# A change to a kernel

A Trainium2 kernel in raw Bass. Each change is traced through the code before it is run; then its result is given, and at the end why.

## The inputs

From the reference program:

~~~python
D_MODEL = 1024
BATCH = 1
SEQ = 1024
DEPTH = 2
DEC_BATCH = 8
DEC_SEQ = 4
PAST_LEN = 2048
PAGE_SIZE = 128
N_PAIRS = DEPTH // 2
N_META = 16
H_A = 4
DK_A = 128
DV_A = 128
H_B = 4
DK_B = 128
DV_B = 128
H_C = 4
DC = 64
H_D = 4
DH_D = 128
H_I = 4
D_IDX = 64
TOPK_MAX = 256
D_FF = 2816
CONV_W = 3
ROPE_THETA = 500000.0
ROT_FRAC = 4
CHUNK = 64
QBLK = 128
EPS = 1e-6
REC_COLS = (H_A * DK_A, H_A * DK_A, H_A * DV_A, H_A * DV_A, H_B * DK_B, H_B * DK_B, H_B * DV_B, H_B * DV_B, 2 * H_B)
ATT_COLS = (H_C * 2 * DC, H_C * 2 * DC, H_C * 2 * DC, H_D * DH_D, DH_D, DH_D, H_I * D_IDX, D_IDX, H_I)
REC_OUT = H_A * DV_A + H_B * DV_B
ATT_OUT = H_C * 2 * DC + H_D * DH_D
kernel_name = 'hybrid_hgrn2_mlstm_diffattn_dsa_step'
~~~

The reference program's inputs, by name, type and shape:

~~~text
x_prompt: float32 [1, 1024, 1024]
x_sample: float32 [8, 4, 1024]
state_hgrn: float32 [1, 8, 4, 128, 128]
state_mlstm_C: float32 [1, 8, 4, 128, 128]
state_mlstm_n: float32 [1, 8, 4, 128]
state_mlstm_m: float32 [1, 8, 4]
state_ffn_conv: float32 [2, 8, 2, 2816]
cache_diff_k: float32 [1, 160, 128, 4, 128]
cache_diff_v: float32 [1, 160, 128, 4, 128]
cache_dsa_k: float32 [1, 160, 128, 128]
cache_dsa_v: float32 [1, 160, 128, 128]
cache_idx_k: float32 [1, 160, 128, 64]
page_table: int32 [8, 16]
meta_tokens: float32 [16, 1024]
norm_gains: float32 [2, 4, 1024]
w_in_rec: float32 [1, 1024, 4104]
b_gates_rec: float32 [1, 2, 4]
lb_logits: float32 [2, 512]
g_norm_hgrn: float32 [1, 128]
g_norm_mlstm: float32 [1, 128]
w_out_rec: float32 [1, 1024, 1024]
w_in_att: float32 [1, 1024, 2628]
diff_lambda: float32 [1, 4, 64]
g_norm_diff: float32 [1, 128]
w_out_att: float32 [1, 1024, 1024]
w_ffn_up: float32 [2, 1024, 5632]
ffn_conv_w: float32 [2, 3, 2816]
ffn_conv_b: float32 [2, 2816]
w_ffn_down: float32 [2, 2816, 1024]
~~~

## The kernel

This version passes the check below. Parts that the changes do not touch are left out, as marked.

~~~python
import math
from contextlib import ExitStack
import numpy as np
import concourse.bass as bass
from concourse import mybir
P = 128
F32 = mybir.dt.float32
F32R = mybir.dt.float32r
U32 = mybir.dt.uint32
I32 = mybir.dt.int32
ACT = mybir.ActivationFunctionType
ALU = mybir.AluOpType
AX = mybir.AxisListType
D = 1024
KD = D // P
# ... lines 16 to 19 left out
T = TP + TS
NT = (T + P - 1) // P
LAST = T - (NT - 1) * P
PTAIL = TP - (NT - 1) * P
CH = [(0, 384), (384, 384), (768, T - 768)]
H = 4
DFF = 2816
NF = DFF // P
PAST, PAGE = 2048, 128
NPG = PAST // PAGE
TOPK = 256
DC = 64
EPS = 1e-6
NEG = -1e30
PICKED = -3e38
def rows_of(m):
    return P if m < NT - 1 else LAST
def products(pe, out, lhs, rhs, first, last):
    pe.matmul(out, lhs[0], rhs[0], start=first, stop=False)
    pe.matmul(out, lhs[0], rhs[1], start=False, stop=False)
    return pe.matmul(out, lhs[1], rhs[0], start=False, stop=last)
def clear_semaphores(nc, handles):
    with nc.Block() as block:
        @block.gpsimd
        def _(pool):
# ... lines 45 to 53 stand in the diff
            return ctx.enter_context(nc.sbuf_tensor(f"{tag}_{name}", shape, dt))
        used = []
        def sem(name):
# ... lines 57 to 79 stand in the diff
        ysq_done = sem("ysq_done")
# ... lines 81 to 87 stand in the diff
        xrs_done = sem("xrs_done")
        xn_done = sem("xn_done")
        turned = sem("turned")
        h_done = sem("h_done")
# ... lines 92 to 216 stand in the diff
            def link(ins):
# ... lines 218 to 263 stand in the diff
def level_width(level):
    b = 64 >> level
    return (NT - 1) * P if b >= 16 else (TP if b >= 4 else T)
def gate_rows(nc, const, h_t, w_gates, b_gates, m0, lb_logits, rows, cols, lb, one_lb, m_out):
    ident = const["ident"]
    with ExitStack() as ctx:
        def sb(name, shape, dt=F32):
            return ctx.enter_context(nc.sbuf_tensor(f"g_{name}", shape, dt))
        used = []
        def sem(name):
            used.append(ctx.enter_context(nc.semaphore(f"g_{name}")))
            return used[-1]
        wg = sb("wg", [P, KD, 2 * H])
        bg = sb("bg", [P, 2 * H])
        m0s = sb("m0s", [H, DB])
        lg = sb("lg", [P, 2, H])
        lgx = sb("lgx", [P, 6, H])
        gc = sb("gc", [P, NT, 2 * H])
        ta = sb("ta", [P, NT, H])
# ... lines 283 to 292 left out
        ps_g = ctx.enter_context(nc.psum_tensor("g_psg", [P, NT, 2 * H], F32))
        ps_r = ctx.enter_context(nc.psum_tensor("g_psr", [H, 2, 3, 512], F32))
        ps_c = ctx.enter_context(nc.psum_tensor("g_psc", [P, NT, 3, H], F32))
# ... lines 296 to 299 left out
        cols_out, lb_sub, lb_exp, chain_s, stored, achain = (
            sem(x) for x in ("cols_out", "lb_sub", "lb_exp", "chain", "stored", "achain"))
        reset = const["reset"]
        ctx.callback(clear_semaphores, nc, used)
        block = ctx.enter_context(nc.Block())
        @block.sync
        def _(sp):
            for dst, src in ((wg[:], w_gates), (bg[:], b_gates.partition_broadcast(P)), (m0s[:], m0), (lg[:], lb_logits)):
                sp.dma_start(dst, src).then_inc(loaded, 16)
            sp.wait_ge(cols_ready, 1)
            with nc.allow_non_contiguous_dma(reason="36 stabilisers"):
                sp.dma_start(m_out[:, 0:1], mr[:, TP - 1:TP]).then_inc(stored, 16)
                sp.dma_start(m_out[:, 1:1 + DB], mr[:, TP + DT - 1:T:DT]).then_inc(stored, 16)
            sp.wait_ge(stored, 32)
# ... lines 314 to 335 left out
        def _(act):
            act.wait_ge(lb_sub, 1)
            nc.scalar.activation(lgx[:, 1:3, :], lg[:], ACT.Exp).then_inc(lb_exp, 1)
            act.wait_ge(abs_done, 1)
            nc.scalar.activation(te[:], ta[:], ACT.Exp, scale=-1.0).then_inc(achain, 1)
            act.wait_ge(achain, 1)
            nc.scalar.activation(ta[:], te[:], ACT.Ln, bias=1.0).then_inc(ln_done, 1)
            act.wait_ge(expo_ready, 1)
            nc.scalar.activation(rows[:, 1, :], mp[:], ACT.Exp).then_inc(rows_exp, 1)
            act.wait_ge(cols_ready, 2)
            nc.scalar.activation(cs[:, 1, :], cs[:, 1, :], ACT.Exp).then_inc(achain, 1)
            nc.scalar.activation(cs[:, 2, :], mr[:], ACT.Exp, scale=-1.0).then_inc(achain, 1)
            act.wait_ge(achain, 3)
            nc.scalar.activation(te[:, 0, 0:1], ta[:, 0, 0:1], ACT.Copy).then_inc(rows_exp, 1)
        @block.vector
        def _(dve):
            n = [0]
            def link(ins):
                n[0] += 1
                ins.then_inc(chain_s, 1)
                dve.wait_ge(chain_s, n[0])
            dve.wait_ge(loaded, 64)
            link(nc.vector.tensor_tensor(lgx[:, 0, :], lg[:, 0, :], lg[:, 1, :], ALU.max))
            nc.vector.tensor_tensor(lg[:], lg[:], lgx[:, 0, :].unsqueeze(1).to_broadcast([P, 2, H]), ALU.subtract).then_inc(lb_sub, 1)
# ... lines 360 to 372 left out
            nc.vector.scalar_tensor_tensor(out=lfc[:], in0=f, scalar=0.0, in1=ta[:], op0=ALU.min, op1=ALU.subtract).then_inc(lf_done, 1)
# ... lines 374 to 386 left out
            nc.vector.tensor_tensor(rows[:, 0, :], br[:], mr[:], ALU.subtract).then_inc(cols_ready, 1)
# ... lines 388 to 395 left out
            nc.vector.tensor_tensor(mp[:], mp[:], rows[:, 0, :], ALU.add).then_inc(expo_ready, 1)
# ... lines 397 to 404 left out
            nc.vector.tensor_tensor(cs[:, 1, TP:T].rearrange("h (b t) -> h b t", t=DT),
                                    cs[:, 0, TP:T].rearrange("h (b t) -> h b t", t=DT),
                                    ra[:, TP + DT - 1:T:DT].unsqueeze(2).to_broadcast([H, DB, DT]), ALU.add).then_inc(cols_ready, 1)
# ... lines 408 to 411 left out
def recurrent_mixers(nc, const, h_t, mix_t, w_units, states_a, states_b, rows, cols, lb, one_lb,
                     g_norms, new_a, new_b):
    ident = const["ident"]
    with ExitStack() as ctx:
        def sb(name, shape, dt=F32):
            return ctx.enter_context(nc.sbuf_tensor(f"r_{name}", shape, dt))
        def psum(name, shape):
            return ctx.enter_context(nc.psum_tensor(f"r_{name}", shape, F32))
        used = []
        def sem(name):
            used.append(ctx.enter_context(nc.semaphore(f"r_{name}")))
            return used[-1]
        E = P + 1
        w_sb = sb("w", [P, 2, KD, 2 * P])
# ... lines 426 to 440 left out
        sq = sb("sq", [P, NT, P])
# ... lines 442 to 448 left out
        ps_t = psum("pst", [P, 4, P])
        ps_u = psum("psu", [P, 512])
        ps_o = psum("pso", [P, 512])
        w_in = [sem("w_in0"), sem("w_in1")]
# ... lines 453 to 466 left out
        block = ctx.enter_context(nc.Block())
        NG = 15
# ... lines 469 to 499 left out
        def _(pe):
            def project(u, i):
# ... lines 502 to 506 left out
                for k in range(KD):
                    if i < 6:
                        t0, tw = CH[i % 3]
# ... lines 510 to 539 left out
            def spread_rows(h, c):
                t0, tw = CH[c]
# ... lines 542 to 647 left out
        def _(act):
            n = [0]
            def link(ins):
                n[0] += 1
                ins.then_inc(achain, 1)
                act.wait_ge(achain, n[0])
            scale = float(P) ** -0.5
            def evacuate(u, i):
# ... lines 656 to 659 left out
                if i < 6:
                    t0, tw = CH[i % 3]
                    dst = (q_t if i < 3 else k_t)[:, u % 2, t0:t0 + tw]
# ... lines 663 to 673 left out
            for u in range(NU):
# ... lines 675 to 684 left out
                for i in range(NG):
# ... lines 686 to 699 left out
                    else:
                        if 1 <= i <= 3:
                            t0, tw = CH[i - 1]
# ... lines 703 to 712 left out
                    if i == 10:
                        for gi, (m0, nn) in enumerate(groups):
# ... lines 715 to 718 left out
                            else:
                                for j in range(nn):
                                    e = nc.scalar.activation(kh[0:r, m0 + j, :], ps_t[0:r, j, :], ACT.Copy,
                                                             scale=cols[0:r, m0 + j, 1, h:h + 1])
# ... lines 723 to 746 left out
        def _(dve):
            n = [0]
            def link(ins):
                n[0] += 1
                ins.then_inc(dchain, 1)
                dve.wait_ge(dchain, n[0])
# ... lines 753 to 795 left out
            for u in range(NU):
# ... lines 797 to 800 left out
                gain = gno[:, 0 if u < H else 1, :].unsqueeze(1).to_broadcast([P, NT, P])
# ... lines 802 to 874 left out
                for gi, (i0, nn) in enumerate(UG):
                    dve.wait_ge(u_done, len(UG) * u + gi + 1)
                    for i in range(i0, i0 + nn):
                        src = s_pr[:, i, 0:e] if i < NT else s_in[:, i - NT, 0:e]
                        dst = s_pr[:, i + 1, 0:e] if i < NT else s_new[:, i - NT, 0:e]
# ... lines 880 to 906 left out
def ffn_up(nc, tag, h2, a_t, w_up, conv, conv_state, conv_out):
    with ExitStack() as ctx:
        def sb(name, shape, dt=F32):
            return ctx.enter_context(nc.sbuf_tensor(f"{tag}_{name}", shape, dt))
        used = []
        def sem(name):
            used.append(ctx.enter_context(nc.semaphore(f"{tag}_{name}")))
            return used[-1]
        w_sb = sb("w", [P, KD, P])
        w2 = sb("w2", [P, 2, 2, KD, P], F32R)
# ... lines 917 to 924 left out
        w_in = sem("w_in")
# ... lines 926 to 937 left out
        stored = sem("stored")
        ctx.callback(clear_semaphores, nc, used)
        block = ctx.enter_context(nc.Block())
        @block.sync
        def _(sp):
            sp.dma_start(w_sb[:], w_up[0:P, :]).then_inc(w_in, 16)
            sp.dma_start(cw[:], conv).then_inc(c_in, 16)
            sp.dma_start(cst[:], conv_state).then_inc(c_in, 16)
            with sp.Fori(1, 2 * NF) as u:
                sp.wait_ge(split_done, u)
                sp.dma_start(w_sb[:], w_up[bass.ds(u * P, P), :]).then_inc(w_in, 16)
            sp.wait_ge(kept, 2 * NF)
            sp.dma_start(conv_out, ost[:]).then_inc(stored, 16)
            sp.wait_ge(stored, 16)
# ... lines 952 to 1063 left out
def att_project(nc, const, h_t, w_att, w_att_i, qc_t, kc_t, v_c, qd_t, kd_t, v_d, qi_t, ki_t, w_i, outs):
    ident = const["ident"]
    rope = const["rope"]
    with ExitStack() as ctx:
        def sb(name, shape):
            return ctx.enter_context(nc.sbuf_tensor(f"p_{name}", shape, F32))
        used = []
        def sem(name):
            used.append(ctx.enter_context(nc.semaphore(f"p_{name}")))
            return used[-1]
        NR, NP_ = 4, 4
        w_sb = sb("w", [P, 2, KD, 512])
# ... lines 1076 to 1080 left out
        ps_t = ctx.enter_context(nc.psum_tensor("p_pst", [P, 4, 4, P], F32))
        w_in = [sem("w_in0"), sem("w_in1")]
        wi_in = sem("wi_in")
        prod, taken, chain, rotated, turned, placed, done_v = (
            sem(x) for x in ("prod", "taken", "chain", "rotated", "turned", "placed", "done_v"))
        stored = [sem(f"stored{i}") for i in range(NR)]
        ctx.callback(clear_semaphores, nc, used)
        block = ctx.enter_context(nc.Block())
# ... lines 1089 to 1093 left out
        def stores(g, m):
            r = rows_of(m)
            rr = slice(m * P, m * P + r)
            return {1: [(kc_o[rr, :], 0, 512)], 2: [(vc_o[rr, :], 0, 512)],
                    4: [(kd_o[rr, :], 0, P), (vd_o[rr, :], P, 2 * P)], 5: [(ki_o[rr, :], 0, 64)]}.get(g, [])
# ... lines 1099 to 1129 left out
            def turn(n):
                g, m = items[n]
                if not turns[g]:
                    return
                r = rows_of(m)
                t = turn_no[n]
                pe.wait_ge(rotated, n + 1)
                if t >= 4:
                    pe.wait_ge(placed, t - 3)
                c0s = {4: [0, 256, 384], 5: [0]}.get(g, [0, 128, 256, 384])
                for i, c0 in enumerate(c0s):
                    x = pe.transpose(ps_t[:, t % 4, i, 0:r], row[0:r, n % NR, c0:c0 + P], ident[0:r, 0:r])
                x.then_inc(turned, 1)
# ... lines 1143 to 1197 left out
            def link(ins):
                cnt[0] += 1
                ins.then_inc(chain, 1)
                dve.wait_ge(chain, cnt[0])
# ... lines 1202 to 1228 left out
def prompt_attention(nc, const, qc_t, kc_t, v_c, qd_t, kd_t, v_d, qi_t, ki_t, w_i, o_t, neg_lam, diff_lambda, g_diff):
    ident, neg = const["ident"], const["neg_future"]
    with ExitStack() as ctx:
        def sb(name, shape):
            return ctx.enter_context(nc.sbuf_tensor(f"a_{name}", shape, F32))
        used = []
        def sem(name):
            used.append(ctx.enter_context(nc.semaphore(f"a_{name}")))
            return used[-1]
# ... lines 1238 to 1245 left out
        stat = sb("stat", [P, 4, 8])
# ... lines 1247 to 1251 left out
        ps_t = ctx.enter_context(nc.psum_tensor("a_pst", [P, 2, 4, P], F32))
# ... lines 1253 to 1256 left out
        mixed, turned, placed, o_done, o_read, osq_done, ovar, ostd, normed = (
            sem(x) for x in ("mixed", "turned", "placed", "o_done", "o_read", "osq_done", "ovar", "ostd", "normed"))
        ctx.callback(clear_semaphores, nc, used)
        block = ctx.enter_context(nc.Block())
# ... lines 1261 to 1301 left out
        def _(sp):
            sp.dma_start(lamp[:], diff_lambda.partition_broadcast(P)).then_inc(loaded, 16)
            sp.dma_start(gd[:], g_diff.partition_broadcast(P)).then_inc(loaded, 16)
            sp.wait_ge(loaded, 32)
# ... lines 1306 to 1388 left out
        def _(act):
            cnt = [0]
            def link(ins):
                cnt[0] += 1
                ins.then_inc(achain, 1)
                act.wait_ge(achain, cnt[0])
            act.wait_ge(lam_sum, 1)
            nc.scalar.activation(le[:, 2:4], le[:, 0:2], ACT.Exp).then_inc(lam_exp, 1)
            def softmax(n):
# ... lines 1398 to 1406 left out
                scale = DC ** -0.5 if kind == "diff" else float(P) ** -0.5
                nc.scalar.activation(p_sb[0:r, k % 4, 0:w], ps_s[0:r, o:o + w], ACT.Exp, bias=stat[0:r, k % 4, 1:2],
                                     scale=scale, accum_out=stat[0:r, k % 4, 2:3]).then_inc(exp_done, 1)
# ... lines 1410 to 1428 left out
            def values(m, hd):
# ... lines 1430 to 1432 left out
                nc.scalar.activation(o_sb[0:r, m % 2, hd, :], ps_o[0:r, j % 2, 0:P], ACT.Copy,
                                     scale=stat[0:r, k % 4, 3:4]).then_inc(o_read, 1)
            def squares(m):
                r = qrows(m)
                act.wait_ge(o_read, 8 * m + 4)
                if m:
                    act.wait_ge(normed, m)
                nc.scalar.activation(osq[0:r], o_sb[0:r, m % 2, 0:4, :], ACT.Square).then_inc(osq_done, 1)
# ... lines 1441 to 1469 left out
        def _(dve):
            cnt = [0]
            def link(ins):
                cnt[0] += 1
                ins.then_inc(chain, 1)
                dve.wait_ge(chain, cnt[0])
# ... lines 1476 to 1483 left out
            def maximum(n):
# ... lines 1485 to 1487 left out
                scale = DC ** -0.5 if kind == "diff" else float(P) ** -0.5
# ... lines 1489 to 1564 left out
def sample_queries(nc, new, qc_t, kc_t, v_c, qd_t, kd_t, v_d, qi_t, ki_t, w_i):
    with ExitStack() as ctx:
        qi_odd = ctx.enter_context(nc.sbuf_tensor("q_qi_odd", [64, 2, TS], F32))
        used = [ctx.enter_context(nc.semaphore(f"q_{n}")) for n in ("odd_in", "steps", "copied")]
        odd_in, steps, copied = used
        ctx.callback(clear_semaphores, nc, used)
        block = ctx.enter_context(nc.Block())
        @block.sync
        def _(sp):
            sp.dma_start(qi_odd[:], qi_t[64:P, :, TP:T]).then_inc(odd_in, 16)
        @block.scalar
        def _(act):
            last = slice((NT - 1) * P, T)
            for dst, src in (("kc", kc_t[:, :, last]), ("kd", kd_t[:, last]), ("ki", ki_t[0:64, last]),
                             ("vc", v_c[0:KL, NT - 1, :]), ("vd", v_d[0:KL, NT - 1, :]), ("w", w_i[0:KL, NT - 1, :])):
                nc.scalar.activation(new[dst][:], src, ACT.Copy).then_inc(copied, 1)
            act.wait_ge(copied, 6)
# ... lines 1582 to 1602 left out
def sample_attention(nc, const, a, new, o_t, neg_lam):
    ident = const["ident"]
# ... lines 1605 to 1608 left out
    with ExitStack() as ctx:
        def sb(name, shape, dt=F32):
            return ctx.enter_context(nc.sbuf_tensor(f"s_{name}", shape, dt))
        used = []
        def sem(name):
            used.append(ctx.enter_context(nc.semaphore(f"s_{name}")))
            return used[-1]
# ... lines 1616 to 1637 left out
        ps_t = ctx.enter_context(nc.psum_tensor("s_pst", [P, 2, 4, P], F32))
# ... lines 1639 to 1646 left out
        block = ctx.enter_context(nc.Block())
        ik_loads = [(b, c) for b in range(DB) for c in range(NQ)]
        loads = []
# ... lines 1650 to 1678 left out
        def _(sp):
            sp.dma_start(tbl[:], a["pages"]).then_inc(S["t_in"], 16)
            sp.dma_start(gd[:], a["g_diff"].partition_broadcast(TS)).then_inc(S["c_in"], 16)
            fetch(sp, 0)
        @block.gpsimd
        def _(pool):
            nc.gpsimd.memset(a_t[:], 0.0).then_inc(S["zeroed"], 1)
            fetch(pool, 1)
# ... lines 1687 to 1799 left out
        def _(act):
            for g, dst in ((0, p_sb), (1, rl)):
                act.wait_ge(S["s_done"], g + 1)
                nc.scalar.activation(dst[:], ps_s[:, 0:NKC], ACT.Relu, scale=64 ** -0.5).then_inc(S["relu_done"], 1)
            act.wait_ge(S["sc_ps"], 1)
            for si, (kind, g) in enumerate(stages):
                act.wait_ge(S["max_done"], si + 1)
                if si:
                    act.wait_ge(S["turned"], 5 * si)
                scale = DC ** -0.5 if kind == "c" else float(P) ** -0.5
                nc.scalar.activation(p_sb[:], ps_s[:, 0:NKC], ACT.Exp, bias=st[:, 1:2], scale=scale,
                                     accum_out=st[:, 2:3]).then_inc(S["exp_done"], 1)
                act.wait_ge(S["o_done"], si + 1)
                if kind == "c":
                    nc.scalar.activation(os_c[:, g, :], ps_o[:], ACT.Copy).then_inc(S["o_read"], 1)
                else:
                    nc.scalar.activation(os_d[:, g, :], ps_o[:, 0:P], ACT.Copy).then_inc(S["o_read"], 1)
            act.wait_ge(S["sel_done"], 1)
            nc.scalar.activation(o_s, ps_s[0:TS, 0:1024].rearrange("p (k e) -> p k e", k=2), ACT.Copy).then_inc(S["sel_read"], 1)
            act.wait_ge(S["sel_read"], 1)
            nc.scalar.activation(osq[:], o_s[:, 0, :], ACT.Square).then_inc(S["osq_done"], 1)
            act.wait_ge(S["ovar"], 1)
            nc.scalar.activation(ost[:, 2, :], ost[:, 1, :], ACT.Sqrt).then_inc(S["ostd"], 1)
            act.wait_ge(S["o_turned"], 1)
            nc.scalar.activation(o_t[:, :, TP:T], ps_t[:, :, :, 0:TS].rearrange("p a b t -> p (a b) t"), ACT.Copy).then_inc(S["o_placed"], 1)
            act.wait_ge(S["o_placed"], 1)
        @block.vector
        def _(dve):
            cnt = [0]
            def link(ins):
                cnt[0] += 1
                ins.then_inc(S["chain"], 1)
                dve.wait_ge(S["chain"], cnt[0])
            link(nc.vector.tensor_scalar(half_c[:, 1:2], const["second_half"][:], neg_lam[:], None, ALU.mult))
            nc.vector.tensor_tensor(half_c[:, 0:1], half_c[:, 1:2], const["first_half"][:], ALU.add).then_inc(S["q_ready"], 1)
# ... lines 1835 to 1839 left out
            nc.vector.tensor_tensor(wsel[:], const["sel_sum"][:], wr1[:].unsqueeze(2).to_broadcast([P, 2, TS]), ALU.mult).then_inc(S["wsel_ready"], 1)
            dve.wait_ge(S["sc_ps"], 1)
            link(nc.vector.tensor_copy(sc[:, 0:PAST], ps_s[0:TS, 0:PAST]))
            nc.vector.tensor_tensor(sc[:, PAST:NKC], ps_s[0:TS, PAST:NKC], const["neg_rows"][:], ALU.add).then_inc(S["sc_out"], 1)
# ... lines 1844 to 1849 left out
            for si, (kind, g) in enumerate(stages):
                if kind == "c":
                    rounds(TOPK // 16)
                    if g == 1:
                        link(nc.vector.tensor_scalar(sc[:], sc[:], PICKED, NEG, ALU.not_equal, ALU.mult))
                        nc.vector.tensor_tensor(sc[:, PAST:NKC], sc[:, PAST:NKC], const["neg_rows"][:], ALU.add).then_inc(S["picked"], 1)
                scale = DC ** -0.5 if kind == "c" else float(P) ** -0.5
                dve.wait_ge(S["s_done"], 2 + si + 1)
                link(nc.vector.tensor_reduce(st[:, 0:1], ps_s[:, 0:NKC], AX.X, ALU.max))
                nc.vector.tensor_scalar(st[:, 1:2], st[:, 0:1], -scale, None, ALU.mult).then_inc(S["max_done"], 1)
# ... lines 1860 to 1866 left out
                for b0 in range(0, NB, 4):
# ... lines 1868 to 1870 left out
                    dve.wait_ge(S["turned"], t + 1)
# ... lines 1872 to 1884 left out
            nc.vector.tensor_scalar(ost[:, 1, :], ost[:, 0, :], 1.0 / P, EPS, ALU.mult, ALU.add).then_inc(S["ovar"], 1)
            dve.wait_ge(S["ostd"], 1)
            link(nc.vector.reciprocal(ost[:, 3, :], ost[:, 2, :]))
            o = o_s[:, 0, :].rearrange("t (h e) -> t h e", e=P)
            link(nc.vector.tensor_tensor(o, o, ost[:, 3, :].unsqueeze(2).to_broadcast([TS, H, P]), ALU.mult))
            nc.vector.tensor_tensor(o, o, gd[:].unsqueeze(1).to_broadcast([TS, H, P]), ALU.mult).then_inc(S["normed"], 1)
def attention_mixer(nc, sb, load_consts, const, a, h_t):
    with ExitStack() as st:
        new_shapes = {"qx": [P, DB, H, 32], "qdx": [P, DB, 32], "qix": [64, DB, 32], "kc": [P, H, KL], "kd": [P, KL],
                      "ki": [64, KL], "vc": [KL, H * P], "vd": [KL, P], "w": [KL, H]}
        new = {n: sb(st, f"new_{n}", shape) for n, shape in new_shapes.items()}
        neg_lam = sb(st, "neg_lam", [P, 1])
        with ExitStack() as qs:
            def t(name, shape):
                return sb(qs, name, shape)
# ... lines 1900 to 1902 left out
            with ExitStack() as rt:
                rc = dict(const, **load_consts(rt, "rope", ["rope"]))
                att_project(nc, rc, h_t, a["w_att"], a["w_att_i"], qc_t, kc_t, v_c, qd_t, kd_t, v_d, qi_t, ki_t, w_i,
                            (a["kc"], a["vc"], a["kd"], a["vd"], a["ki"]))
            o_t = h_t
            with ExitStack() as rt:
                rc = dict(const, **load_consts(rt, "prompt", ["neg_future"]))
# ... lines 1910 to 1912 left out
        with ExitStack() as rt:
            rc = dict(const, **load_consts(rt, "sample", ["sel", "sel_sum", "sel_tok", "sel_back", "hot", "negs", "neg_rows",
                                                          "first_half", "second_half"]))
            sample_attention(nc, rc, a, new, o_t, neg_lam)
def build(nc, a):
    x_mid = nc.dram_tensor("x_mid", (T, D), F32, kind="Internal").ap()
    with ExitStack() as ctx:
        def sb(stack, name, shape, dtype=F32, side=None):
            return stack.enter_context(nc.sbuf_tensor(name, shape, dtype, side=side))
        def load_consts(stack, tag, names):
            tiles = {n: sb(stack, f"c_{n}", list(a[n].shape)) for n in names}
            done = stack.enter_context(nc.semaphore(f"{tag}_consts"))
            with nc.Block() as block:
                @block.sync
                def _(sp):
                    for n in names:
                        sp.dma_start(tiles[n][:], a[n]).then_inc(done, 16)
                    sp.wait_ge(done, 16 * len(names))
            clear_semaphores(nc, [done])
            return tiles
        const = load_consts(ctx, "all", ["ident"])
        gain = a["gains_row"]
# ... lines 1935 to 1941 stand in the diff
            rc = dict(const, **load_consts(rt, "rec", names))
            rows = sb(rt, "rows", [H, 2, T])
            cols = sb(rt, "cols", [P, NT, 3, H])
            lb, one_lb = sb(rt, "lb", [P, H]), sb(rt, "one_lb", [P, H])
            gate_rows(nc, rc, h_t, a["w_gates"], a["b_gates"], a["m0"], a["lb_logits"], rows, cols, lb, one_lb,
                      a["m_new"])
            recurrent_mixers(nc, rc, h_t, mix_t, a["w_rec"], a["state_a"], a["state_b"], rows, cols, lb, one_lb,
                             a["g_rec"], a["new_a"], a["new_b"])
        h_mem.close()
        h2 = sb(h_mem, "h2_0", [P, 2, KD, T], F32R)
        project_add_norm(nc, "r0", const, a["x"], lambda k, t0, n: mix_t[:, k, t0:t0 + n], KD, a["w_out_rec"],
                         gain[0, 1], x_mid, gain_c[0, 2], h2, parts=True)
        mid_mem.close()
        a_t = sb(mid_mem, "a_t0", [P, NF * T], side="right")
        ffn_up(nc, "f0", h2, a_t, a["w_up"][0], a["conv"][0], a["conv_state"][0], a["conv_new"][0])
# ... lines 1957 to 1963 stand in the diff
        project_add_norm(nc, "r1", const, x_mid, lambda k, t0, n: h_t[:, k, t0:t0 + n], KD, a["w_out_att"],
                         gain[1, 1], x_mid, gain_c[1, 2], h2, parts=True)
        h_mem.close()
        a_t = sb(h_mem, "a_t1", [P, NF * T])
        ffn_up(nc, "f1", h2, a_t, a["w_up"][1], a["conv"][1], a["conv_state"][1], a["conv_new"][1])
        mid_mem.close()
        project_add_norm(nc, "d1", const, x_mid, lambda k, t0, n: a_t[:, k * T + t0:k * T + t0 + n], NF, a["w_down"][1],
                         gain[1, 3], a["y"], None, None)
        h_mem.close()
def shape_tables():
    i = np.arange(P)
    s, t = i[:, None], i[None, :]
    masks = np.zeros((P, LEVELS + 1, P), np.float32)
    for lv in range(LEVELS):
        b = 64 >> lv
        masks[:, lv, :] = (s // (2 * b) == t // (2 * b)) & (s % (2 * b) < b) & (t % (2 * b) >= b)
    masks[:, LEVELS, :] = s == t
    tail = np.concatenate([np.zeros(PTAIL, int), 1 + np.arange(TS) // DT])
# ... lines 1982 to 1999 left out
    used = hq < 16
    sel = np.zeros((P, 2, H, TS), np.float32)
    for g in range(2):
        for rr in row[used]:
            sel[rr, g, hq[rr] // 4, (4 * g + j[rr]) * DT + hq[rr] % 4] = 1
    sel_sum = sel.sum(2)
# ... lines 2006 to 2008 left out
    hot[row[used], hq[used] // 4] = 1
# ... lines 2010 to 2098 left out
~~~

## The check

Each version is built for the chip and then run in the instruction-level simulator with its race detector on. The run must end, and the outputs must be finite and agree with the reference within bounds. A version can fail by a data race, a semaphore race, a deadlock, NaN or inf, wrong values, a read of memory that it has not written, or a refusal by the build. The simulator fills memory that was never written with NaN and refuses most reads of bytes that still belong to an earlier tile.

## Change 1, to the kernel above

~~~diff
--- before.py
+++ after.py
@@ -45,9 +45,92 @@
             for s in handles:
                 pool.sem_clear(s)
 TG = 3
-WK = 2
-NW = 4
-def project_add_norm(nc, tag, const, x_in, act_t, kb, w_dram, gain_post, x_out, gain_next, h_t, parts=False):
+def norm_rows(nc, tag, const, x_in, gain, h_t):
+    ident = const["ident"]
+    with ExitStack() as ctx:
+        def sb(name, shape):
+            return ctx.enter_context(nc.sbuf_tensor(f"{tag}_{name}", shape, F32))
+        used = []
+        def sem(name):
+            used.append(ctx.enter_context(nc.semaphore(f"{tag}_{name}")))
+            return used[-1]
+        NX = 3
+        xt = sb("xt", [P, NX, D])
+        sq = sb("sq", [P, D])
+        stat = sb("stat", [P, NT, 4])
+        xn = sb("xn", [P, 2, D])
+        gn = sb("gn", [P, KD])
+        ps_t = ctx.enter_context(nc.psum_tensor(f"{tag}_pst", [P, 2, KD, P], F32))
+        x_loaded = [sem(f"x_loaded{i}") for i in range(NX)]
+        gain_in = sem("gain_in")
+        sq_done = sem("sq_done")
+        var_done = sem("var_done")
+        std_done = sem("std_done")
+        rs_done = sem("rs_done")
+        xn_done = sem("xn_done")
+        turned = sem("turned")
+        h_done = sem("h_done")
+        ctx.callback(clear_semaphores, nc, used)
+        block = ctx.enter_context(nc.Block())
+        @block.sync
+        def _(sp):
+            for m in range(NT):
+                if m == 1:
+                    sp.dma_start(gn[:], gain).then_inc(gain_in, 16)
+                if m >= NX:
+                    sp.wait_ge(xn_done, m - NX + 1)
+                r = rows_of(m)
+                sp.dma_start(xt[0:r, m % NX, :], x_in[m * P:m * P + r, :]).then_inc(x_loaded[m % NX], 16)
+        @block.tensor
+        def _(pe):
+            for m in range(NT):
+                r = rows_of(m)
+                pe.wait_ge(xn_done, m + 1)
+                if m >= 2:
+                    pe.wait_ge(h_done, m - 1)
+                for k in range(KD):
+                    t = pe.transpose(ps_t[:, m % 2, k, 0:r], xn[0:r, m % 2, k * P:(k + 1) * P], ident[0:r, 0:r])
+                t.then_inc(turned, 1)
+        @block.scalar
+        def _(act):
+            def squares(m):
+                r = rows_of(m)
+                act.wait_ge(x_loaded[m % NX], 16 * (m // NX + 1))
+                if m:
+                    act.wait_ge(sq_done, m)
+                nc.scalar.activation(sq[0:r, :], xt[0:r, m % NX, :], ACT.Square,
+                                     accum_out=stat[0:r, m, 0:1]).then_inc(sq_done, 1)
+            squares(0)
+            for m in range(NT):
+                r = rows_of(m)
+                act.wait_ge(var_done, m + 1)
+                nc.scalar.activation(stat[0:r, m, 2:3], stat[0:r, m, 1:2], ACT.Sqrt).then_inc(std_done, 1)
+                if m + 1 < NT:
+                    squares(m + 1)
+                act.wait_ge(rs_done, m + 1)
+                if m >= 2:
+                    act.wait_ge(turned, m - 1)
+                nc.scalar.activation(xn[0:r, m % 2, :], xt[0:r, m % NX, :], ACT.Copy,
+                                     scale=stat[0:r, m, 3:4]).then_inc(xn_done, 1)
+        @block.vector
+        def _(dve):
+            dve.wait_ge(gain_in, 16)
+            def spread(m):
+                r = rows_of(m)
+                dve.wait_ge(turned, m + 1)
+                nc.vector.tensor_tensor(h_t[:, :, m * P:m * P + r], ps_t[:, m % 2, :, 0:r],
+                                        gn[:].unsqueeze(2).to_broadcast([P, KD, r]), ALU.mult).then_inc(h_done, 1)
+            for m in range(NT):
+                r = rows_of(m)
+                dve.wait_ge(sq_done, m + 1)
+                nc.vector.tensor_scalar(stat[0:r, m, 1:2], stat[0:r, m, 0:1], 1.0 / D, EPS,
+                                        ALU.mult, ALU.add).then_inc(var_done, 1)
+                dve.wait_ge(std_done, m + 1)
+                nc.vector.reciprocal(stat[0:r, m, 3:4], stat[0:r, m, 2:3]).then_inc(rs_done, 1)
+                if m >= 1:
+                    spread(m - 1)
+            spread(NT - 1)
+def project_add_norm(nc, tag, const, x_in, act_t, kb, w_dram, gain_post, x_out, gain_next, h_t, parts=False, depth=3):
     ident = const["ident"]
     with ExitStack() as ctx:
         def sb(name, shape, dt=F32):
@@ -57,23 +140,29 @@
             used.append(ctx.enter_context(nc.semaphore(f"{tag}_{name}")))
             return used[-1]
         NX = 3
-        loads = kb // WK
+        NG = NT // TG
+        STEPS = NG * kb
+        w_sb = sb("w", [P, 2, D])
+        w2 = sb("w2", [P, depth, 2, D], F32R)
+        l2 = sb("l2", [P, depth, 2, TG * P], F32R)
         xt = sb("xt", [P, NX, D])
         sq = sb("sq", [P, D])
         stat = sb("stat", [P, NT, 8])
-        if act_t is not None:
-            yt = sb("yt", [P, TG, D])
-            gp = sb("gp", [P, D])
-            w_sb = sb("w", [P, NW, WK, D])
-            ps_y = ctx.enter_context(nc.psum_tensor(f"{tag}_psy", [P, TG, D], F32))
-        w_in = [sem(f"w_in{i}") for i in range(NW)]
-        w_used = sem("w_used")
+        yt = sb("yt", [P, TG, D])
+        gp = sb("gp", [P, D])
+        ps_y = ctx.enter_context(nc.psum_tensor(f"{tag}_psy", [P, TG, D], F32))
         if h_t is not None:
             xn = sb("xn", [P, 2, D])
             gn = sb("gn", [P, KD])
             whole = sb("whole", [P, KD, P]) if parts else None
             ps_t = ctx.enter_context(nc.psum_tensor(f"{tag}_pst", [P, KD, P], F32))
-        x_in_sem = [sem(f"x_in{i}") for i in range(NX)]
+        w_in = [sem(f"w_in{i}") for i in range(2)]
+        w_high = sem("w_high")
+        w_split = sem("w_split")
+        l_high = sem("l_high")
+        l_split = sem("l_split")
+        step_done = sem("step_done")
+        x_loaded = [sem(f"x_loaded{i}") for i in range(NX)]
         gains_in = sem("gains_in")
         y_done = sem("y_done")
         y_read = sem("y_read")
@@ -81,7 +170,7 @@
         yvar_done = sem("yvar_done")
         ystd_done = sem("ystd_done")
         x_new = sem("x_new")
-        x_out_sem = [sem(f"x_out{i}") for i in range(NX)]
+        stored = [sem(f"stored{i}") for i in range(NX)]
         xsq_done = sem("xsq_done")
         xvar_done = sem("xvar_done")
         xstd_done = sem("xstd_done")
@@ -92,125 +181,138 @@
         dve_chain = sem("dve_chain")
         ctx.callback(clear_semaphores, nc, used)
         block = ctx.enter_context(nc.Block())
-        def stores(m):
-            return [(x_out[m * P:m * P + rows_of(m), :], 0, rows_of(m))] if x_out is not None else []
-        def stored(m):
-            return 16 * sum(len(stores(i)) for i in range(m % NX, m + 1, NX))
+        END = STEPS + 16
+        def tile_at(s, lag):
+            for m in range(NT):
+                if (m // TG + 1) * kb + lag + 2 * (m % TG) == s:
+                    return m
+            return None
         @block.sync
         def _(sp):
-            if act_t is not None:
-                sp.dma_start(gp[:], gain_post.partition_broadcast(P)).then_inc(gains_in, 16)
+            sp.dma_start(w_sb[:, 0], w_dram[:, 0, :]).then_inc(w_in[0], 16)
+            sp.dma_start(w_sb[:, 1], w_dram[:, 1, :]).then_inc(w_in[1], 16)
+            sp.dma_start(gp[:], gain_post.partition_broadcast(P)).then_inc(gains_in, 16)
             if h_t is not None:
                 sp.dma_start(gn[:], gain_next).then_inc(gains_in, 16)
-            def load(m):
-                r = rows_of(m)
-                if m >= NX:
-                    if stores(m - NX):
-                        sp.wait_ge(x_out_sem[m % NX], stored(m - NX))
-                    if h_t is not None:
-                        sp.wait_ge(xn_done, m - NX + 1)
-                sp.dma_start(xt[0:r, m % NX, :], x_in[m * P:m * P + r, :]).then_inc(x_in_sem[m % NX], 16)
-            def load_w(n_load):
-                g, c = divmod(n_load, loads)
-                if n_load >= NW:
-                    pg, pc = divmod(n_load - NW, loads)
-                    if pc == loads - 1:
-                        sp.wait_ge(y_done, TG * (pg + 1))
-                    else:
-                        sp.wait_ge(w_used, pg * (loads - 1) + pc + 1)
-                sp.dma_start(w_sb[:, n_load % NW], w_dram[:, c * WK:(c + 1) * WK, :]).then_inc(w_in[n_load % NW], 16)
-            def load_ws(a, b):
-                for n_load in range(a, min(b, loads * (NT // TG))):
-                    load_w(n_load)
-            if act_t is not None:
-                load_ws(0, NW)
-            for m in range(min(2, NT)):
-                load(m)
-            if act_t is not None:
-                load_ws(NW, loads + NW)
-            for m in range(NT):
-                if act_t is not None and m % TG == 0 and m:
-                    load_ws((m // TG) * loads + NW, (m // TG + 1) * loads + NW)
-                if m + 2 < NT:
-                    load(m + 2)
-                if act_t is not None:
+            for s in range(2, END):
+                if s < STEPS:
+                    sp.wait_ge(w_split, s - 1)
+                    sp.dma_start(w_sb[:, s % 2], w_dram[:, s % kb, :]).then_inc(w_in[s % 2], 16)
+                m = tile_at(s, 1)
+                if m is not None:
+                    r = rows_of(m)
+                    if m >= NX:
+                        sp.wait_ge(stored[m % NX], 16 * (m // NX))
+                        if h_t is not None:
+                            sp.wait_ge(xn_done, m - NX + 1)
+                    sp.dma_start(xt[0:r, m % NX, :], x_in[m * P:m * P + r, :]).then_inc(x_loaded[m % NX], 16)
+                m = tile_at(s, 5)
+                if m is not None:
+                    r = rows_of(m)
                     sp.wait_ge(x_new, m + 1)
-                else:
-                    sp.wait_ge(x_in_sem[m % NX], 16 * (m // NX + 1))
-                for dst, r0, nr in stores(m):
-                    sp.dma_start(dst, xt[r0:r0 + nr, m % NX, :]).then_inc(x_out_sem[m % NX], 16)
+                    sp.dma_start(x_out[m * P:m * P + r, :], xt[0:r, m % NX, :]).then_inc(stored[m % NX], 16)
             for i in range(NX):
-                last = (NT - 1 - i) // NX * NX + i
-                if stores(last):
-                    sp.wait_ge(x_out_sem[i], stored(last))
+                sp.wait_ge(stored[i], 16 * ((NT - 1 - i) // NX + 1))
         @block.tensor
         def _(pe):
-            def turn(m):
-                r = rows_of(m)
-                pe.wait_ge(xn_done, m + 1)
-                if m >= 1:
-                    pe.wait_ge(h_done, m)
-                for k in range(KD):
-                    t = pe.transpose(ps_t[:, k, 0:r], xn[0:r, m % 2, k * P:(k + 1) * P], ident[0:r, 0:r])
-                t.then_inc(turned, 1)
-            for g in range(NT // TG):
-                tiles = range(TG * g, TG * g + TG)
-                for c in range(loads if act_t is not None else 0):
-                    n_load = g * loads + c
-                    pe.wait_ge(w_in[n_load % NW], 16 * (n_load // NW + 1))
-                    for k in range(c * WK, (c + 1) * WK):
-                        for m in tiles:
-                            r = rows_of(m)
-                            if k == 0 and g:
-                                pe.wait_ge(y_read, m - TG + 1)
-                            for n in range(2):
-                                mm = pe.matmul(ps_y[0:r, m % TG, n * 512:(n + 1) * 512], act_t(k, m * P, r),
-                                               w_sb[:, n_load % NW, k % WK, n * 512:(n + 1) * 512],
-                                               start=(k == 0), stop=(k == kb - 1))
-                            if k == kb - 1:
-                                mm.then_inc(y_done, 1)
-                            elif k % WK == WK - 1 and m == tiles[-1]:
-                                mm.then_inc(w_used, 1)
-                    if h_t is not None and g and c in (1, 2, 3):
-                        turn(TG * (g - 1) + c - 1)
-                if h_t is not None and (act_t is None or g == NT // TG - 1):
-                    for m in tiles:
-                        turn(m)
+            for s in range(END):
+                g, k = divmod(s, kb)
+                if s < STEPS:
+                    pe.wait_ge(w_split, s + 1)
+                    pe.wait_ge(l_split, s + 1)
+                    for t in range(TG):
+                        if k == 0 and g:
+                            pe.wait_ge(y_read, TG * (g - 1) + t + 1)
+                        for n in range(2):
+                            mm = products(pe, ps_y[:, t, n * 512:(n + 1) * 512],
+                                          [l2[:, s % depth, i, t * P:(t + 1) * P] for i in range(2)],
+                                          [w2[:, s % depth, i, n * 512:(n + 1) * 512] for i in range(2)], k == 0, k == kb - 1)
+                        if k == kb - 1:
+                            mm.then_inc(y_done, 1)
+                        elif t == TG - 1:
+                            mm.then_inc(step_done, 1)
+                m = tile_at(s, 7)
+                if h_t is not None and m is not None:
+                    r = rows_of(m)
+                    pe.wait_ge(xn_done, m + 1)
+                    if m:
+                        pe.wait_ge(h_done, m)
+                    for i in range(KD):
+                        x = pe.transpose(ps_t[:, i, 0:r], xn[0:r, m % 2, i * P:(i + 1) * P], ident[0:r, 0:r])
+                    x.then_inc(turned, 1)
+        def slot_free(eng, s):
+            if s < depth:
+                return
+            g, k = divmod(s - depth, kb)
+            if k == kb - 1:
+                eng.wait_ge(y_done, TG * (g + 1))
+            else:
+                eng.wait_ge(step_done, g * (kb - 1) + k + 1)
+        @block.gpsimd
+        def _(pool):
+            for s in range(STEPS):
+                g, k = divmod(s, kb)
+                t0 = g * TG * P
+                n = min(TG * P, T - t0)
+                slot_free(pool, s)
+                nc.gpsimd.tensor_copy(l2[:, s % depth, 0, 0:n], act_t(k, t0, n)).then_inc(l_high, 1)
+                pool.wait_ge(l_high, s + 1)
+                nc.gpsimd.tensor_tensor(l2[:, s % depth, 1, 0:n], act_t(k, t0, n), l2[:, s % depth, 0, 0:n].bitcast(F32),
+                                        ALU.subtract).then_inc(l_split, 1)
         @block.scalar
         def _(act):
-            for m in range(NT):
-                r = rows_of(m)
-                if act_t is not None:
-                    act.wait_ge(y_done, m + 1)
-                    if m and h_t is None:
+            for s in range(END):
+                if s < STEPS:
+                    act.wait_ge(w_in[s % 2], 16 * (s // 2 + 1))
+                    slot_free(act, s)
+                    nc.scalar.activation(w2[:, s % depth, 0, :], w_sb[:, s % 2], ACT.Copy).then_inc(w_high, 1)
+                if s >= kb and s % kb == depth - 2:
+                    g = s // kb - 1
+                    for m in range(TG * g, TG * g + TG):
+                        act.wait_ge(y_done, m + 1)
+                        if m >= TG:
+                            act.wait_ge(x_new, m - TG + 1)
+                        nc.scalar.activation(yt[0:rows_of(m), m % TG, :], ps_y[0:rows_of(m), m % TG, :],
+                                             ACT.Copy).then_inc(y_read, 1)
+                m = tile_at(s, 2)
+                if m is not None:
+                    r = rows_of(m)
+                    act.wait_ge(y_read, m + 1)
+                    if m:
                         act.wait_ge(ysq_done, m)
-                    if m >= TG:
-                        act.wait_ge(x_new, m - TG + 1)
-                    nc.scalar.activation(yt[0:r, m % TG, :], ps_y[0:r, m % TG, :], ACT.Copy).then_inc(y_read, 1)
-                    act.wait_ge(y_read, m + 1)
+                        if h_t is not None and m > 1:
+                            act.wait_ge(xsq_done, m - 1)
                     nc.scalar.activation(sq[0:r, :], yt[0:r, m % TG, :], ACT.Square,
                                          accum_out=stat[0:r, m, 0:1]).then_inc(ysq_done, 1)
+                m = tile_at(s, 3)
+                if m is not None:
+                    r = rows_of(m)
                     act.wait_ge(yvar_done, m + 1)
                     nc.scalar.activation(stat[0:r, m, 2:3], stat[0:r, m, 1:2], ACT.Sqrt).then_inc(ystd_done, 1)
                 if h_t is None:
                     continue
-                if act_t is not None:
+                m = tile_at(s, 4)
+                if m is not None:
+                    r = rows_of(m)
                     act.wait_ge(x_new, m + 1)
-                    act.wait_ge(ysq_done, m + 1)
-                else:
-                    act.wait_ge(x_in_sem[m % NX], 16 * (m // NX + 1))
-                if m:
-                    act.wait_ge(xsq_done, m)
-                nc.scalar.activation(sq[0:r, :], xt[0:r, m % NX, :], ACT.Square,
-                                     accum_out=stat[0:r, m, 4:5]).then_inc(xsq_done, 1)
-                act.wait_ge(xvar_done, m + 1)
-                nc.scalar.activation(stat[0:r, m, 6:7], stat[0:r, m, 5:6], ACT.Sqrt).then_inc(xstd_done, 1)
-                act.wait_ge(xrs_done, m + 1)
-                if m >= 2:
-                    act.wait_ge(turned, m - 1)
-                nc.scalar.activation(xn[0:r, m % 2, :], xt[0:r, m % NX, :], ACT.Copy,
-                                     scale=stat[0:r, m, 7:8]).then_inc(xn_done, 1)
-                act.wait_ge(xsq_done, m + 1)
+                    act.wait_ge(ysq_done, min(m + 1 + (m % TG < TG - 1), NT))
+                    if m:
+                        act.wait_ge(xsq_done, m)
+                    nc.scalar.activation(sq[0:r, :], xt[0:r, m % NX, :], ACT.Square,
+                                         accum_out=stat[0:r, m, 4:5]).then_inc(xsq_done, 1)
+                m = tile_at(s, 5)
+                if m is not None:
+                    r = rows_of(m)
+                    act.wait_ge(xvar_done, m + 1)
+                    nc.scalar.activation(stat[0:r, m, 6:7], stat[0:r, m, 5:6], ACT.Sqrt).then_inc(xstd_done, 1)
+                m = tile_at(s, 6)
+                if m is not None:
+                    r = rows_of(m)
+                    act.wait_ge(xrs_done, m + 1)
+                    if m >= 2:
+                        act.wait_ge(turned, m - 1)
+                    nc.scalar.activation(xn[0:r, m % 2, :], xt[0:r, m % NX, :], ACT.Copy,
+                                         scale=stat[0:r, m, 7:8]).then_inc(xn_done, 1)
         @block.vector
         def _(dve):
             chain = [0]
@@ -218,46 +320,56 @@
                 chain[0] += 1
                 ins.then_inc(dve_chain, 1)
                 dve.wait_ge(dve_chain, chain[0])
-            dve.wait_ge(gains_in, 16 * ((act_t is not None) + (h_t is not None)))
-            def spread(m):
-                r = rows_of(m)
-                dve.wait_ge(turned, m + 1)
-                c = slice(m * P, m * P + r)
-                g = gn[:].unsqueeze(2).to_broadcast([P, KD, r])
-                if not parts:
-                    nc.vector.tensor_tensor(h_t[:, :, c], ps_t[:, :, 0:r], g, ALU.mult).then_inc(h_done, 1)
-                    return
-                x = nc.vector.tensor_tensor(whole[:, :, 0:r], ps_t[:, :, 0:r], g, ALU.mult)
-                x.then_inc(h_done, 1)
-                dve.wait_ge(h_done, m + 1)
-                link(nc.vector.tensor_copy(h_t[:, 0, :, c], whole[:, :, 0:r]))
-                link(nc.vector.tensor_tensor(h_t[:, 1, :, c], whole[:, :, 0:r], h_t[:, 0, :, c].bitcast(F32), ALU.subtract))
-            for m in range(NT):
-                r = rows_of(m)
-                if act_t is not None:
+            for s in range(END):
+                if s < STEPS:
+                    dve.wait_ge(w_high, s + 1)
+                    nc.vector.tensor_tensor(w2[:, s % depth, 1, :], w_sb[:, s % 2], w2[:, s % depth, 0, :].bitcast(F32),
+                                            ALU.subtract).then_inc(w_split, 1)
+                if s == 0:
+                    dve.wait_ge(gains_in, 16 * (1 + (h_t is not None)))
+                m = tile_at(s, 2)
+                if m is not None:
+                    r = rows_of(m)
                     dve.wait_ge(ysq_done, m + 1)
                     nc.vector.tensor_scalar(stat[0:r, m, 1:2], stat[0:r, m, 0:1], 1.0 / D, EPS,
                                             ALU.mult, ALU.add).then_inc(yvar_done, 1)
+                m = tile_at(s, 3)
+                if m is not None:
+                    r = rows_of(m)
                     dve.wait_ge(ystd_done, m + 1)
                     link(nc.vector.reciprocal(stat[0:r, m, 3:4], stat[0:r, m, 2:3]))
                     link(nc.vector.scalar_tensor_tensor(out=yt[0:r, m % TG, :], in0=yt[0:r, m % TG, :],
                                                         scalar=stat[0:r, m, 3:4], in1=gp[0:r, :],
                                                         op0=ALU.mult, op1=ALU.mult))
-                    dve.wait_ge(x_in_sem[m % NX], 16 * (m // NX + 1))
+                    dve.wait_ge(x_loaded[m % NX], 16 * (m // NX + 1))
                     nc.vector.tensor_tensor(xt[0:r, m % NX, :], xt[0:r, m % NX, :], yt[0:r, m % TG, :],
                                             ALU.add).then_inc(x_new, 1)
                 if h_t is None:
-                    dve.wait_ge(x_new, m + 1)
                     continue
-                dve.wait_ge(xsq_done, m + 1)
-                nc.vector.tensor_scalar(stat[0:r, m, 5:6], stat[0:r, m, 4:5], 1.0 / D, EPS,
-                                        ALU.mult, ALU.add).then_inc(xvar_done, 1)
-                dve.wait_ge(xstd_done, m + 1)
-                nc.vector.reciprocal(stat[0:r, m, 7:8], stat[0:r, m, 6:7]).then_inc(xrs_done, 1)
-                if m >= 1:
-                    spread(m - 1)
-            if h_t is not None:
-                spread(NT - 1)
+                m = tile_at(s, 4)
+                if m is not None:
+                    r = rows_of(m)
+                    dve.wait_ge(xsq_done, m + 1)
+                    nc.vector.tensor_scalar(stat[0:r, m, 5:6], stat[0:r, m, 4:5], 1.0 / D, EPS,
+                                            ALU.mult, ALU.add).then_inc(xvar_done, 1)
+                m = tile_at(s, 5)
+                if m is not None:
+                    r = rows_of(m)
+                    dve.wait_ge(xstd_done, m + 1)
+                    nc.vector.reciprocal(stat[0:r, m, 7:8], stat[0:r, m, 6:7]).then_inc(xrs_done, 1)
+                m = tile_at(s, 9)
+                if m is not None:
+                    r = rows_of(m)
+                    c = slice(m * P, m * P + r)
+                    g = gn[:].unsqueeze(2).to_broadcast([P, KD, r])
+                    dve.wait_ge(turned, m + 1)
+                    if not parts:
+                        nc.vector.tensor_tensor(h_t[:, :, c], ps_t[:, :, 0:r], g, ALU.mult).then_inc(h_done, 1)
+                        continue
+                    nc.vector.tensor_tensor(whole[:, :, 0:r], ps_t[:, :, 0:r], g, ALU.mult).then_inc(h_done, 1)
+                    dve.wait_ge(h_done, m + 1)
+                    link(nc.vector.tensor_copy(h_t[:, 0, :, c], whole[:, :, 0:r]))
+                    link(nc.vector.tensor_tensor(h_t[:, 1, :, c], whole[:, :, 0:r], h_t[:, 0, :, c].bitcast(F32), ALU.subtract))
 CHUNK_ENDS = [m * P + P - 1 for m in range(NT - 1)] + [TP - 1] + [TP + DT * b + DT - 1 for b in range(DB)]
 LEVELS = 7
 NU = 2 * H
@@ -1935,7 +2047,7 @@
         gain_c = a["gains_col"]
         h_mem, mid_mem = ExitStack(), ExitStack()
         h_t = sb(h_mem, "h_t0", [P, KD, T])
-        project_add_norm(nc, "n0", const, a["x"], None, 0, None, None, None, gain_c[0, 0], h_t)
+        norm_rows(nc, "n0", const, a["x"], gain_c[0, 0], h_t)
         mix_t = sb(mid_mem, "mix_t", [P, KD, T], side="right")
         with ExitStack() as rt:
             names = ["level_masks", "neg_upper", "neg_tail", "row_mask", "col_mask", "reset", "sel4"]
@@ -1957,7 +2069,7 @@
         h_mem.close()
         h_t = sb(h_mem, "h_t1", [P, KD, T])
         project_add_norm(nc, "d0", const, x_mid, lambda k, t0, n: a_t[:, k * T + t0:k * T + t0 + n], NF, a["w_down"][0],
-                         gain[0, 3], x_mid, gain_c[1, 0], h_t)
+                         gain[0, 3], x_mid, gain_c[1, 0], h_t, depth=2)
         mid_mem.close()
         attention_mixer(nc, sb, load_consts, const, a, h_t)
         h2 = sb(mid_mem, "h2_1", [P, 2, KD, T], F32R, side="right")
~~~

### Trace

**Step 1. The hunks in order.**
- Hunk 1: `WK`, `NW` go. `norm_rows` is new: `xt` (3 slots), `xn` (2), `ps_t` [P,2,8,P] (two banks per slot), nine named semaphore groups.
- Hunk 2: `project_add_norm` gains `depth=3`. New are `w_sb` [P,2,D], `w2` and `l2` in F32R with `depth` slots, and `w_high`, `w_split`, `l_high`, `l_split`, `step_done`, `x_loaded`, `stored`.
- Hunk 3: renames `x_out_sem` to `stored`.
- Hunk 4: the bodies of SP, PE and ACT become loops over `s` up to `END = STEPS + 16`, placed by `tile_at(s, lag)`. Pool now splits the activations.
- Hunk 5: DVE takes the same form.
- Hunk 6: `n0` calls `norm_rows`. Hunk 7: `d0` passes `depth=2`.

**Step 2. Constants.** `CH` ends at `T - 768`. The reference has SEQ 1024, 16 meta tokens, and 8×4 sample tokens, so TP = 1040, T = 1072, NT = 9, LAST = 48. TG = 3 gives NG = 3. For `r0` and `r1`, kb = KD = 8: STEPS = 24, END = 40. For `d0` and `d1`, kb = 22: STEPS = 66, END = 82.

**Step 3. norm_rows.** Could a slot be overwritten early? SP loads m=3 into slot 0 after `xn_done` >= 1, which is ACT's last read of tile 0. ACT writes `xn` slot 0 for m=2 after `turned` >= 1. PE refills `ps_t` slot 0 for m=2 after `h_done` >= 1. At m=8, `xn_done` >= 6, `turned` >= 7 and `h_done` >= 7 have the same form. The `sq` rewrite waits `sq_done`. The gain load is issued at m=1 with no wait before it, so DVE's leading `gain_in` wait is met. PSUM slots lie in separate bank pairs. This function is ordered.

**Step 4. Weight ring.** `w_sb[:, s % 2]` is reloaded after `w_split` >= s-1, meaning step s-2 is split. DVE's split comes after `w_high`, so ACT's read is finished too. ACT waits `w_in[s % 2]` at 16*(s//2+1); for s=2 that is 32 on `w_in[0]`, and its second load is issued only after the first was consumed. Only one load per semaphore is in flight, so the full increment means landed data.

**Step 5. w2 and l2 reuse.** `slot_free(eng, s)` with depth 3, kb 8: s=3 maps to step 0 and `step_done` >= 1; s=10 maps to step 7 and `y_done` >= 3; s=11 maps to step 8 and `step_done` >= 8. PE increments `step_done` on seven steps per group, so step 8 yields the eighth. Pool's subtraction waits `l_high` >= s+1, so the copy whose result it reads is complete. Both Pool operands are in SBUF, never PSUM. Counts and placement agree.

**Step 6. Last group's columns.** For g=2, t0 = 768 and n = min(384, 304) = 304, while PE reads `l2` columns up to 384. Are columns 304..383 unwritten? Groups 0 and 1 wrote all 384 in every slot. The surplus results fall in rows 48..127 of `ps_y` tile 2, and evacuation takes `0:rows_of(m)`. Finite and unused.

**Step 7. Space.** `ps_y` takes 12 KiB (6 banks) and `ps_t` 4 KiB (2 banks): 8 banks exactly. For `d0`, locals are 12288+4096+288+12288+4096+8192+16384+6144+8192+32 = 72000 bytes. With `a_t0` 94336, `h_t1` 34304 and `ident` 512 the total is 201152, under about 212992. For `r0`, 87360 + 34304 + 68608 + 512 = 190784. Both fit.

**Step 8. The shared `sq` scratch, kb = 8.** ACT's squares of `yt` for m=3 come at s = 18 and their `xsq_done` wait is for >= 2 only, while the `xt` squares for m=2 were issued at s = 16. Can the two writes overlap? At s = 17 ACT waits `xvar_done` >= 3, and DVE issues that after `xsq_done` >= 3. The earlier write is complete. Within a group, the `ysq_done` wait of `min(m + 1 + (m % TG < TG - 1), NT)` covers the opposite order.

**Step 9. PSUM hand-over.** PE restarts tile t of group g after `y_read` >= 3(g-1)+t+1, i.e. 1, 2, 3 for g=1. For `ps_t`, tile m at lag 7 waits `h_done` >= m; DVE frees tile m-1 at lag 9, the same s inside a group. DVE's work at that s needs `w_high` and a `turned` already given, neither depending on PE's new transpose. No cycle there.

**Step 10. ACT's evacuation, all its trips.** The condition is `if s >= kb and s % kb == depth - 2`, then `g = s // kb - 1` and `act.wait_ge(y_done, m + 1)`. It stands outside `if s < STEPS`. With kb=8, depth=3 it fires when s % 8 == 1:
- s = 9: g = 0, m = 0..2, `y_done` 1..3.
- s = 17: g = 1, m = 3..5, `y_done` 4..6, `x_new` 1..3. Tile 2's `x_new` is made at DVE's s = 15, so it is available.
- s = 25: g = 2, m = 6..8, `y_done` 7..9. This one lies beyond STEPS = 24 and is needed.
- s = 33: is this inside the loop? END = 40, so yes. 33 % 8 = 1 and g = 33 // 8 - 1 = 3, so m = 9, 10, 11.

For m = 9 ACT executes `act.wait_ge(y_done, 10)`. PE increments `y_done` only under `if s < STEPS` with `k == kb - 1`: s = 7, 15, 23, three increments each, total 9. Nothing else increments it. `g` is not checked against NG, and `rows_of(9)` simply returns LAST, so Python raises nothing there.

**Step 11. What stays behind the wait.** Tile 8's last `tile_at` places on ACT are lag 4 at s = 24+4+4 = 32, lag 5 at 33 and lag 6 at 34. The phantom evacuation comes before s = 33's Sqrt, so `xstd_done` never reaches 9. DVE stops at lag 5 of tile 8 on `xstd_done` >= 9, and PE later stops on `xn_done` >= 9. The block never ends.

**Step 12. The kb = 22 calls.** `d0` with depth 2 fires at s = 22, 44, 66; the next is 88, beyond END = 82. `d1` with depth 3 fires at 23, 45, 67; the next is 89. Both are clean, so the fault belongs to `r0` and `r1`, where a 16-step tail holds two multiples of kb = 8.

**Step 13. Weighing.** `r0` is the first call of the new `project_add_norm`. Before it runs only `norm_rows`, found ordered, and unchanged mixers. No earlier race or bad read emerged inside `r0`. The wait for a tenth `y_done` is unsatisfiable on every schedule, independent of timing. The forecast is a hang in `r0`, with ACT at s = 33 waiting for `y_done` >= 10 while the semaphore stays at 9.

Verdict before the run: it deadlocks (chance of passing: 2 in 100).

### Result

The version deadlocked.

~~~text
DeadlockException: Deadlock detected!
simulate(): machine quiescent with 25 timeline(s) still parked — deadlock:
  core 0 I-5604: parked on SemWait { wait: SyncWait { sync_type: semaphore, id: 199, ant_name: Some("r0_h_done"), wait_mode: sem_ge_imm, wait_value: Some(7), wait_reg: None }, receive_overhead_ns: 29 }
  core 0 I-5937: parked on SemWait { wait: SyncWait { sync_type: semaphore, id: 184, ant_name: Some("r0_y_done"), wait_mode: sem_ge_imm, wait_value: Some(10), wait_reg: None }, receive_overhead_ns: 4 }
  core 0 I-6159: parked on SemWait { wait: SyncWait { sync_type: semaphore, id: 195, ant_name: Some("r0_xstd_done"), wait_mode: sem_ge_imm, wait_value: Some(9), wait_reg: None }, receive_overhead_ns: 7 }
[cut]
~~~

## Trying a fix

Step 10 found this fault: `r0_y_done` parked at `wait_value: Some(10)` is ACT's extra evacuation at s = 33, g = 3. The 9 on `r0_xstd_done` is DVE's tile 8; the 7 on `r0_h_done` is PE's tile 7 waiting behind it. A repair must bound the evacuation to NG groups.

~~~diff
--- before.py
+++ after.py
@@ -267,5 +267,5 @@
                     slot_free(act, s)
                     nc.scalar.activation(w2[:, s % depth, 0, :], w_sb[:, s % 2], ACT.Copy).then_inc(w_high, 1)
-                if s >= kb and s % kb == depth - 2:
+                if kb <= s < STEPS + kb and s % kb == depth - 2:
                     g = s // kb - 1
                     for m in range(TG * g, TG * g + TG):
~~~

With kb = 8 the evacuation fires at s = 9, 17 and 25 only, so `y_done` is asked for at most 9. ACT then reaches tile 8's Sqrt at s = 33, which frees DVE and its `h_done` for PE; the last placement, lag 9, is s = 37, below END = 40. The kb = 22 calls keep their three trips. No count or space changes. The remaining risk is a fault in `d0`, `r1` or `d1`, which the first hang kept from running. Chance of passing: 93 in 100.

The patched version passed the check.

The run confirms that the extra evacuation was the only fault stopping the check; the patched version was not run on a chip. The patch cures the fault: it removes a trip that had no tile, keeps every wait on the nine real tiles, and gives up no overlap or part of the change. A test of `g` against `NG` before the inner loop would serve as well.

## Why change 1 failed

The code decides it: a wait must not ask for more than the increments ever made, and nothing bounded `g` by `NG`. In the kernel before the change, ACT took its `y_done` waits from `for m in range(NT)`, at most 9. The Trainium skill's page on debugging hangs lists an unsatisfiable semaphore wait as a cause, so a chip would hang too; not run.

The trace in hindsight. The forecast was right, by the true cause. Step 10 decided it. Step 11 is right about DVE but false in "PE later stops on `xn_done` >= 9". PE stops earlier, turning tile 7 at s = 33, on `h_done` >= 7, since DVE's spread of tile 6 stands behind its `xstd_done` wait. Step 9 misses this wait: it says that DVE's work at that s needs `w_high` and a `turned`. At s = 33 no `w_high` is waited for, and `xstd_done` >= 9 comes before the spread. Its finding that there is no cycle through PE's new transpose still holds. Step 1 misplaces two lines, without effect on the verdict: `depth=3` enters the signature in hunk 1, and `stored` comes in hunk 3 only. Step 12's counts for kb = 22 hold: 66 and 67 are the last firings. The patched version settles that no other fault in the printed hunks stops the check. Step 13 leans on mixers whose lines are largely left out.

To carry over. When per-tile work is moved into one step loop with a fixed drain tail, list every s up to the loop's end at which each modulo condition fires, for each call's kb. Compare the highest wait with the total of the increments.
